# A change to a kernel

A Trainium2 kernel in raw Bass. Each change is traced through the code before it is run; then its result is given, and at the end why.

## The inputs

From the reference program:

~~~python
D_MODEL = 1024
BATCH = 1
SEQ = 256
DEPTH = 2
RMS_EPS = 1e-6
L2_EPS = 1e-6
NEG_INF = -1e30
DN_HEADS = 4
DN_HEAD_DIM = 128
DN_WIDTH = DN_HEADS * DN_HEAD_DIM
DN_CONV = 4
DN_CHUNK = 64
SC_GROUPS = 4
SC_WIDTH = SC_GROUPS * 128
SC_CONV = 3
SWA_Q_HEADS = 16
SWA_KV_HEADS = 2
SWA_HEAD_DIM = 64
SWA_WINDOW = 128
SWA_BLOCK = 128
FFN_DIM = 3584
N_EXPERTS = 8
TOP_K = 2
EXPERT_DIM = 3584
EVEN_IN_SIZES = (DN_WIDTH, DN_WIDTH, DN_WIDTH,
                 DN_WIDTH,
                 DN_HEADS, DN_HEADS,
                 SC_WIDTH, SC_WIDTH, SC_WIDTH)
EVEN_IN = sum(EVEN_IN_SIZES)
EVEN_MIX = DN_WIDTH + SC_WIDTH
ODD_IN_SIZES = (SWA_Q_HEADS * SWA_HEAD_DIM, SWA_KV_HEADS * SWA_HEAD_DIM, SWA_KV_HEADS * SWA_HEAD_DIM)
ODD_IN = sum(ODD_IN_SIZES)
ODD_MIX = SWA_Q_HEADS * SWA_HEAD_DIM
kernel_name = "hybrid_deltanet_shortconv_swa_moe"
_drawn_inputs = setup_inputs
def setup_inputs(seed: int = 0) -> dict:
    key = jax.random.key(seed)
    ks = iter(jax.random.split(key, 32))
    f32 = jnp.float32
    ne = (DEPTH + 1) // 2
    no = DEPTH // 2
    def dense(shape, fan_in):
        return jax.random.normal(next(ks), shape, f32) * (fan_in ** -0.5)
    def gain(shape):
        return 1.0 + 0.05 * jax.random.normal(next(ks), shape, f32)
    x = jax.random.normal(next(ks), (BATCH, SEQ, D_MODEL), f32)
    a_init = jax.random.uniform(next(ks), (ne, DN_HEADS), f32, 1.0, 16.0)
    dt = jnp.exp(jax.random.uniform(next(ks), (ne, DN_HEADS), f32,
                                    float(np.log(1e-3)), float(np.log(1e-1))))
    return {
        "x": x,
        "ev_norm1": gain((ne, D_MODEL)),
        "ev_w_in": dense((ne, D_MODEL, EVEN_IN), D_MODEL),
        "ev_conv_qkv": dense((ne, DN_CONV, 3 * DN_WIDTH), DN_CONV),
        "ev_a_log": jnp.log(a_init),
        "ev_dt_bias": dt + jnp.log(-jnp.expm1(-dt)),
        "ev_o_norm": gain((ne, DN_HEAD_DIM)),
        "ev_conv_sc": dense((ne, SC_CONV, SC_WIDTH), SC_CONV),
        "ev_w_out": dense((ne, EVEN_MIX, D_MODEL), EVEN_MIX),
        "ev_norm2": gain((ne, D_MODEL)),
        "ev_ffn_w1": dense((ne, D_MODEL, FFN_DIM), D_MODEL),
        "ev_ffn_w3": dense((ne, D_MODEL, FFN_DIM), D_MODEL),
        "ev_ffn_w2": dense((ne, FFN_DIM, D_MODEL), FFN_DIM),
        "od_norm1": gain((no, D_MODEL)),
        "od_w_in": dense((no, D_MODEL, ODD_IN), D_MODEL),
        "od_q_norm": gain((no, SWA_HEAD_DIM)),
        "od_k_norm": gain((no, SWA_HEAD_DIM)),
        "od_sinks": 0.5 * jax.random.normal(next(ks), (no, SWA_Q_HEADS), f32),
        "od_w_out": dense((no, ODD_MIX, D_MODEL), ODD_MIX),
        "od_norm2": gain((no, D_MODEL)),
        "od_router": dense((no, D_MODEL, N_EXPERTS), D_MODEL),
        "od_moe_w1": dense((no, N_EXPERTS, D_MODEL, EXPERT_DIM), D_MODEL),
        "od_moe_w3": dense((no, N_EXPERTS, D_MODEL, EXPERT_DIM), D_MODEL),
        "od_moe_w2": dense((no, N_EXPERTS, EXPERT_DIM, D_MODEL), EXPERT_DIM),
    }
def setup_inputs(seed=0):
    import zlib
    import numpy as np
    out = dict(_drawn_inputs(seed))
    spreads = {}
    factors = {'od_q_norm': 2.837, 'od_k_norm': 2.747, 'od_sinks': 16.594}
    for name, (base, spread) in spreads.items():
        noise = np.random.default_rng([zlib.crc32(name.encode()), seed]).standard_normal(out[name].shape)
        drawn = base * np.exp(spread * noise) if base else spread * noise
        out[name] = __import__('jax').numpy.asarray(drawn.astype(out[name].dtype))
    for name, factor in factors.items():
        out[name] = (out[name] * factor).astype(out[name].dtype)
    return out
~~~

## The kernel

This version passes the check below. Parts that the changes do not touch are left out, as marked.

~~~python
from contextlib import ExitStack
import numpy as np
import concourse.bass as bass
from concourse import mybir
F32 = mybir.dt.float32
F32R = mybir.dt.float32r
I32 = mybir.dt.int32
ALU = mybir.AluOpType
ACT = mybir.ActivationFunctionType
AX = mybir.AxisListType
P = 128
D = 1024
T = 256
TT = T // P
KD = D // P
H = 4
GW = 512
F = 3584
NF = F // GW
FC = GW // P
NE = 8
CAP = P
QH, KVH, HD = 16, 2, 64
GRP = QH // KVH
UNIT = KD * GW
HALF = UNIT // 2
NS = 3
EPS = 1e-6
NEG = -1e30
LEVELS = 7
U_Q, U_K, U_V, U_CG, U_XIN, U_BG, U_Z, U_OUT0, U_FFN = 0, 1, 2, 3, 4, 5, 6, 7, 9
# ... lines 32 to 34 left out
U_MOE = U_ROUTER + 1
U_PASS = 3 * NF * NE
EVEN_COL = {U_Q: 0, U_K: 512, U_V: 1024, U_Z: 1536, U_BG: 2056, U_CG: 2568, U_XIN: 3080}
C_ID, C_UI, C_US, C_ONE, C_IOTA, C_MAIN = 0, 128, 256, 384, 512, 640
# ... lines 39 to 57 left out
def band(t, k, n):
    return t[:, 0:k * n].rearrange("p (k n) -> p k n", k=k)
def build_program(nc, a, out, upto=4, dbg=None):
    with ExitStack() as ctx:
        def sb(name, shape, dt=F32):
            return ctx.enter_context(nc.sbuf_tensor(name, shape, dt))
        def sem(names):
            return [ctx.enter_context(nc.semaphore(n)) for n in names.split()]
        raw = [sb(f"raw{s}", [P, UNIT]) for s in range(NS)]
# ... lines 67 to 78 left out
        ident, upper, strict, ones, iota = (cst[:, c:c + P] for c in (C_ID, C_UI, C_US, C_ONE, C_IOTA))
        def view(t, at, *shape):
            v = t[:, at:at + int(np.prod(shape))]
            if len(shape) == 1:
                return v
            names = "abcd"[:len(shape)]
            return v.rearrange(f"p ({' '.join(names)}) -> p {' '.join(names)}",
                               **{k: s for k, s in zip(names[1:], shape[1:])})
        def ar(at, *shape):
            return view(arena, at, *shape)
        def sm(at, *shape):
            return view(small, at, *shape)
        def over_heads(x, n=H):
            return x.unsqueeze(1).to_broadcast([P, n, x.shape[1]])
        def along(x, n):
            return x.unsqueeze(2).to_broadcast([P, x.shape[1], n])
        xn = ar(0, TT, D)
# ... lines 96 to 117 stand in the diff
        kT = ar(5120, KVH, T)
        masks = ar(5632, 2, P)
        hsq = ar(5888, TT, QH + KVH, HD)
        prob = [ar(5888 + 1024 * n, 1024) for n in range(2)]
# ... lines 122 to 133 left out
        beta, gdec, Gc = sm(24, TT, H), sm(32, TT, H), sm(40, TT, H)
        pre, ey, eb, t4, t5, t6 = (sm(48 + 8 * n, TT, H) for n in range(6))
        kd, kg = sm(96, H), sm(100, H)
        alog, dtb, onorm = sm(104, H), sm(108, H), sm(112, 1)
# ... lines 138 to 143 left out
        ps = [ctx.enter_context(nc.psum_tensor(f"ps{n}", [P, GW], F32)) for n in range(8)]
        H1, H3, TP, Y = ps[0:2], ps[2:4], ps[4:6], ps[6:8]
        def heads(t):
            return t[:, :].rearrange("p (h i) -> p h i", i=P)
        def pairs(t):
            return t[:, :].rearrange("p (k t) -> p k t", k=2)
        raw_full = sem("raw_full0 raw_full1 raw_full2")
        hi_ready, lo_ready, unit_used = sem("hi_ready lo_ready unit_used")
        dve_step, act_step = sem("dve_step act_step")
        x_in, cst_in, par_in, wab_in, lev_in, gain_in, x_again, mask_in = sem(
            "x_in cst_in par_in wab_in lev_in gain_in x_again mask_in")
        n_sq, n_ms, n_rt, xn_ready, hT_ps, hThi_ready, hT_ready = sem(
            "n_sq n_ms n_rt xn_ready hT_ps hThi_ready hT_ready")
        out_ps, out_added = sem("out_ps out_added")
        sil_ready, a_ready, aT_ps, aThi_ready, aTlo_ready, y_done, y_added = sem(
            "sil_ready a_ready aT_ps aThi_ready aTlo_ready y_done y_added")
        steps = {"dve": 0, "act": 0}
        def linker(eng, name, s):
            def link(ins):
                steps[name] += 1
                ins.then_inc(s, 1)
                eng.wait_ge(s, steps[name])
            return link
        def load(sp, u, s, dst, src):
            if not (isinstance(u, int) and u < NS):
                sp.wait_ge(lo_ready, 2 * (u - NS + 1))
            sp.dma_start(dst, src).then_inc(raw_full[s], 16)
# ... lines 171 to 177 left out
        def split_lo(dve, u, s, size=UNIT, halves=(0, 1)):
            for h in halves:
                part = slice(h * size // 2, (h + 1) * size // 2)
                dve.wait_ge(hi_ready, 2 * u + h + 1)
                dve.tensor_tensor(wlo[s][:, part], raw[s][:, part], whi[s][:, part].bitcast(F32),
                                  ALU.subtract).then_inc(lo_ready, 1)
        def hi_u(act, u, size=UNIT):
            split_hi(act, u, u % NS, u // NS, size)
        def lo_u(dve, u, size=UNIT):
            split_lo(dve, u, u % NS, size)
# ... lines 188 to 191 left out
        def tokens_by_columns(pe, u, to, tile, n=GW, s=None, left=None, fresh=None):
# ... lines 193 to 202 left out
        def act_norm(act, n, src, between=()):
# ... lines 204 to 214 left out
        def dve_norm(dve, n, link, before=(), between=()):
# ... lines 216 to 228 left out
        def dve_transposed(dve, n0):
            for b in range(4):
                dve.wait_ge(hThi_ready, n0 + b + 1)
                dve.tensor_tensor(hTlo[:, 2 * b:2 * b + 2, :], pairs(ps[b]),
                                  hThi[:, 2 * b:2 * b + 2, :].bitcast(F32), ALU.subtract).then_inc(hT_ready, 1)
# ... lines 234 to 253 left out
        w1f, w3f = (a[n][0].rearrange("(k p) n -> p k n", p=P) for n in ("ev_ffn_w1", "ev_ffn_w3"))
# ... lines 255 to 257 left out
        def ffn_col(w):
            return lambda i: w[:, :, bass.ds(i * GW, GW)]
        def moe_col(w, e):
            return lambda i: w[bass.ds(e, 1), :, :, bass.ds(i * GW, GW)].rearrange("e p k n -> p (e k) n")
# ... lines 262 to 271 stand in the diff
            with sp.Fori(2, NF) as i:
                load(sp, u0 + 3 * i - 1, 2, band(raw[2], KD, GW), w1(i))
                load(sp, u0 + 3 * i, 0, band(raw[0], KD, GW), w3(i))
                load(sp, u0 + 3 * i + 1, 1, band(raw[1], FC, D), w2(i - 1))
            load(sp, u0 + 3 * NF - 1, 2, band(raw[2], FC, D), w2(NF - 1))
        def act_silu(act, tiles, u, g):
# ... lines 278 to 280 left out
            for t in range(tiles):
                act.activation(sil[:, t, :], H1[t][:, :], ACT.Silu).then_inc(sil_ready, 1)
        def act_aT(act, tiles, g):
            for t in range(tiles):
                act.wait_ge(aT_ps, g + t + 1)
                act.copy(aThi[:, t], TP[t][:, :].rearrange("p (c i) -> p c i", c=FC)).then_inc(aThi_ready, 1)
# ... lines 287 to 291 left out
        def dve_aT(dve, tiles, g):
            for t in range(tiles):
                dve.wait_ge(aThi_ready, g + t + 1)
                dve.tensor_tensor(aTlo[:, t], TP[t][:, :].rearrange("p (c i) -> p c i", c=FC),
                                  aThi[:, t].bitcast(F32), ALU.subtract).then_inc(aTlo_ready, 1)
        def pe_up(pe, u, s, to, tiles, left=None, fresh=None):
# ... lines 298 to 313 left out
        (pads, wab_hi, wab_lo, ab_done, proj_taken, gates_in, gates_exp, g_ready, gc_ps,
         conv_done, silu_done, l2_sq, l2_ps, l2_ms, l2_rt, l2_done, row_ready, row_ps, eG_ready,
         diff_ready, dec_exp, nat_ps, nat_ready, kk_ps, kk_taken, qdec_ready, tri_init, aoff_ready,
         m1_ps, m1_ready, upd_ps, T_ready, B_ready, u_ps, u_ready, s1_ps, s1_ready, ws_ps, vnew_ready,
         o_ps, o_sq, o_ssq, o_ms, o_rt, mix_ready, mix_hi, mix_lo) = sem(
            "pads wab_hi wab_lo ab_done proj_taken gates_in gates_exp g_ready gc_ps "
            "conv_done silu_done l2_sq l2_ps l2_ms l2_rt l2_done row_ready row_ps eG_ready "
# ... lines 321 to 337 stand in the diff
                act.dma_start(gain, a["ev_norm1"].to_broadcast([P, D])).then_inc(gain_in, 16)
                act.dma_start(wab.rearrange("p (k n) -> p k n", k=KD),
                              column_block(a["ev_w_in"][0], 4 * GW, 2 * H)).then_inc(wab_in, 16)
                act.dma_start(small[:, 104:320], a["params"]).then_inc(par_in, 16)
                act_norm(act, 0, (x_in, 16))
                act.wait_ge(wab_in, 16)
                act.copy(wabhi[:, :], wab).then_inc(wab_hi, 1)
                for u in (U_Q, U_K, U_V):
                    hi_u(act, u)
                act.wait_ge(xn_ready, 2)
                act.dma_start(lev, a["consts"][:, C_LEV:C_MASK].rearrange("p (n i) -> p n i", i=P)).then_inc(lev_in, 16)
# ... lines 349 to 355 stand in the diff
                act.activation(alog, alog, ACT.Exp).then_inc(gates_exp, 1)
                act.wait_ge(pads, 1)
                for n in range(3):
                    take(n, conv_in[n][:, :, 3:3 + T])
# ... lines 360 to 410 stand in the diff
                    act.copy(hThi[:, 4 * n:4 * n + 4, :], x).then_inc(mix_hi, 1)
                act.dma_start(gain, a["ev_norm2"].to_broadcast([P, D])).then_inc(gain_in, 16)
                for u in (U_FFN, U_FFN + 1):
                    hi_u(act, u)
            @block.vector
            def _(dve):
# ... lines 417 to 422 left out
                dve.tensor_tensor(wablo[:, :], wab, wabhi[:, :].bitcast(F32), ALU.subtract).then_inc(wab_lo, 1)
                lo_u(dve, U_Q)
                dve.wait_ge(ab_done, 1)
                dve.tensor_copy(ab_chan, ps[1][0:2 * H, 0:T]).then_inc(ab_rows, 1)
# ... lines 427 to 446 left out
                link(dve.scalar_tensor_tensor(gdec, t6, -1.0, over_heads(alog, TT), ALU.mult, ALU.mult))
                link(dve.tensor_scalar(eb, eb, 1.0, None, ALU.add))
                dve.reciprocal(beta, eb).then_inc(g_ready, 1)
                dve.wait_ge(gc_ps, 1)
# ... lines 451 to 456 stand in the diff
                    steps["dve"] += H
                    dve.wait_ge(dve_step, steps["dve"])
                    for j in range(1, taps):
                        for c in range(H):
                            ins = dve.scalar_tensor_tensor(dst[:, c, :], src[:, c, j:j + T], w[:, c, j:j + 1],
                                                           dst[:, c, :], ALU.mult, ALU.add)
                            if j < taps - 1:
                                ins.then_inc(dve_step, 1)
                        if j < taps - 1:
                            steps["dve"] += H
                            dve.wait_ge(dve_step, steps["dve"])
                    return ins
                for n, x in enumerate((Q, K, V)):
                    dve.wait_ge(proj_taken, 2 * n + 2)
                    conv(x, conv_in[n], convw[:, H * n:H * n + H], 4).then_inc(conv_done, 1)
                    if n < 2:
                        lo_u(dve, U_XIN + n)
                dve.wait_ge(proj_taken, 8)
                dve.wait_ge(unit_used, 5)
                for b in range(2):
# ... lines 477 to 562 stand in the diff
                                      ALU.subtract).then_inc(mix_lo, 1)
                lo_u(dve, U_FFN)
                dve.wait_ge(x_again, 16)
                for n in range(4):
# ... lines 567 to 569 left out
                    dve.wait_ge((out_ps, unit_used)[t], (h + 1, U_OUT0 + h + 1)[t])
                    x = xres[:, t, h * GW:h * GW + GW]
                    dve.tensor_tensor(x, x, ps[n][:, :], ALU.add).then_inc(out_added, 1)
            @block.tensor
            def _(pe):
# ... lines 575 to 579 left out
                for k in range(KD):
                    ins = product(pe, ps[1][0:2 * H, 0:T], wh[:, k], wl[:, k], hThi[:, k, :], hTlo[:, k, :],
                                  k == 0, k == KD - 1)
                ins.then_inc(ab_done, 1)
# ... lines 584 to 599 stand in the diff
                    ins = pe.transpose(ps[0][:, t * 2 * H:(t + 1) * 2 * H], ab_chan[:, t * P:t * P + P],
                                       ident[0:2 * H, 0:2 * H])
                ins.then_inc(ab_done, 1)
                project(1)
                pe.wait_ge(g_ready, 1)
# ... lines 605 to 688 stand in the diff
                    for t in range(TT):
                        ins = tokens_by_columns(pe, u, ps[2 * h + t][:, :], t)
                        ins.then_inc((out_ps, unit_used)[t], 1)
        if upto >= 2:
          with nc.Block() as block:
            u0, n0 = U_FFN, U_FFN // NS
# ... lines 695 to 704 left out
            def _(act):
                act_norm(act, 1, (out_added, 4))
                act_silu(act, TT, u0, 0)
                with act.Fori(1, NF) as i:
                    w1, w3, w2 = unit_of(i)
# ... lines 710 to 721 left out
            def _(dve):
# ... lines 723 to 737 left out
                def step(i, last):
                    w1, w3, w2 = unit_of(i)
# ... lines 740 to 759 left out
            def _(pe):
# ... lines 761 to 773 left out
                def step(i):
                    w1, w3, w2 = unit_of(i)
# ... lines 776 to 788 left out
        if upto >= 3:
# ... lines 790 to 792 left out
          with nc.Block() as block:
# ... lines 794 to 799 left out
            def _(act):
# ... lines 801 to 823 left out
                for j in range(8):
# ... lines 825 to 827 left out
                    for h in range(4):
                        hh = 4 * g + h
                        at = place(h) * keys
# ... lines 831 to 927 left out
            def _(pe):
# ... lines 929 to 948 left out
                def scores(j):
# ... lines 950 to 952 left out
                    for h in range(4):
                        hh = 4 * g + h
                        rows = slice(HD * (hh % 2), HD * (hh % 2) + HD)
                        keys = P * (1 + t)
                        at = (h // 2) * keys
# ... lines 958 to 969 left out
                def values(j):
# ... lines 971 to 974 left out
                    for h in range(4):
                        hh = 4 * g + h
                        to = ps[6 + hh // 8][:, (hh % 8) * HD:(hh % 8) * HD + HD]
# ... lines 978 to 1011 left out
        if upto >= 4:
          GATHER = [H1[1], H3[1]]
          SCATTER = [H1[1], H3[1], H1[1], H3[1]]
# ... lines 1015 to 1019 left out
          with nc.Block() as block:
            out_t = out[0].rearrange("(t p) d -> p t d", p=P)
            def units(q, e, i):
                u0 = U_MOE + U_PASS * q + 3 * NF * e
# ... lines 1024 to 1068 left out
            def _(act):
# ... lines 1070 to 1080 left out
                def step(q, e, i, before_w3=None, before_aT=None, split_w1=True):
                    n0 = uses(q, e)
                    w1, w3, w2 = units(q, e, i)
# ... lines 1084 to 1122 left out
            def _(dve):
# ... lines 1124 to 1202 left out
                def step(q, e, i, first=None, scat=None, after_gate=None):
                    w1, w3, w2 = units(q, e, i)
# ... lines 1205 to 1231 left out
                def moe(q):
                    n0 = NE * q
# ... lines 1234 to 1254 left out
            def _(pe):
# ... lines 1256 to 1294 left out
                def scatter(n, part):
# ... lines 1296 to 1298 left out
                    for j in part:
# ... lines 1300 to 1302 left out
                        to = SCATTER[j][:, :]
# ... lines 1304 to 1353 left out
    row = lambda v: np.broadcast_to(np.asarray(v).reshape(1, -1), (P, np.asarray(v).size))
# ... lines 1355 to 1372 left out
~~~

## The check

Each version is built for the chip and then run in the instruction-level simulator with its race detector on. The run must end, and the outputs must be finite and agree with the reference within bounds. A version can fail by a data race, a semaphore race, a deadlock, NaN or inf, wrong values, a read of memory that it has not written, or a refusal by the build. The simulator fills memory that was never written with NaN and refuses most reads of bytes that still belong to an earlier tile.

## Change 1, to the kernel above

~~~diff
--- before.py
+++ after.py
@@ -96,22 +96,24 @@
         gain = ar(2048, D)
         Q, K, V = ar(0, H, T), ar(1024, H, T), ar(2048, H, T)
         conv_in = [ar(3072 + H * (3 + T) * n, H, 3 + T) for n in range(3)]
-        l2 = ar(3072, 2, GW)
+        sq = [ar(6180, H, T), ar(3072, H, T)]
         KN = ar(3072, 2, H, P)
         Vn = ar(4096, TT, H, P)
-        attnT = ar(5120, TT, H, P)
+        attnT = view(raw[0], 0, TT, H, P)
+        Achunk = view(raw[0], TT * GW, TT, H, P)
         zs = ar(6180, H, T)
         ysc = ar(7204, H, T)
         cgx = ar(8228, H, 2 + T)
-        Achunk = [ar(2048, H, P), ar(2560, H, P)]
-        Tm, Bm = ar(8228, H, P), ar(8740, H, P)
-        Aoff, M1 = ar(9252, H, P), ar(9764, H, P)
         osq = ar(8228, 2, GW)
         S1 = ar(1024, H, P)
         wT = ar(1536, H, P)
         lev = xres[:, 0, 0:LEVELS * P].rearrange("p (n i) -> p n i", i=P)
         rowbuf = [xres[:, 1, n * GW:(n + 1) * GW].rearrange("p (h i) -> p h i", h=H) for n in range(2)]
-        eG = rowbuf[1]
+        Tm, Bm = (ar(8228, H, P), ar(2048, H, P)), (ar(8740, H, P), ar(2560, H, P))
+        Aoff, M1 = (ar(9252, H, P), ar(5120, H, P)), (ar(9764, H, P), rowbuf[0])
+        eG = ar(5632, H, P)
+        rr = sm(320, 2, TT, H)
+        bk, so, so2, om, orr = (sm(336 + 8 * n, TT, H) for n in range(5))
         qkv = ar(0, TT, D + 2 * KVH * HD)
         qT = ar(2560, KD, T)
         kdup = ar(4608, TT, KVH, 2, HD)
@@ -262,10 +264,11 @@
         ffn_down = lambda i: w2f[bass.ds(i, 1)].rearrange("b p c n -> p (b c) n")
         def moe_down(e):
             return lambda i: w2m[bass.ds(e * NF + i, 1)].rearrange("b p c n -> p (b c) n")
-        def first_loads(sp, u0, w1, w3):
-            load(sp, u0, 0, band(raw[0], KD, GW), w1(0))
-            load(sp, u0 + 1, 1, band(raw[1], KD, GW), w3(0))
-            load(sp, u0 + 2, 2, band(raw[2], KD, GW), w1(1))
+        def first_loads(sp, u0, w1, w3, order=(0, 1, 2)):
+            for n in order:
+                load(sp, u0 + n, n, band(raw[n], KD, GW), (w1(0), w3(0), w1(1))[n])
+                if order[0] and n == 2:
+                    sp.wait_ge(o_ps, 2)
         def swiglu_loads(sp, u0, w1, w3, w2):
             load(sp, u0 + 3, 0, band(raw[0], KD, GW), w3(1))
             load(sp, u0 + 4, 1, band(raw[1], FC, D), w2(0))
@@ -321,17 +324,22 @@
             "diff_ready dec_exp nat_ps nat_ready kk_ps kk_taken qdec_ready tri_init aoff_ready "
             "m1_ps m1_ready upd_ps T_ready B_ready u_ps u_ready s1_ps s1_ready ws_ps vnew_ready "
             "o_ps o_sq o_ssq o_ms o_rt mix_ready mix_hi mix_lo")
-        PROJ = [ps[4:6], ps[6:8]]
+        PROJ = [ps[4:6], ps[6:8], ps[0:2]]
+        O = [ps[4], ps[6]]
         ab_chan = ar(9400 + KD * 2 * H, T)[0:2 * H]
         ab_rows, = sem("ab_rows")
+        BANKS = [0, 1, 0, 1, 0, 1, 2]
         PAIR = [slice(0, 2), slice(2, 4)]
+        NAT = [4, 5, 2, 3]
+        BLOCKS = [(t, b) for t in range(TT) for b in range(2)]
+        brow_taken, = sem("brow_taken")
         with nc.Block() as block:
             @block.sync
             def _(sp):
                 sp.dma_start(xres[:, :, :], a["x"][0].rearrange("(t p) d -> p t d", p=P)).then_inc(x_in, 16)
                 for u in range(U_FFN):
                     load(sp, u, u % NS, *even_unit(u))
-                first_loads(sp, U_FFN, ffn_col(w1f), ffn_col(w3f))
+                first_loads(sp, U_FFN, ffn_col(w1f), ffn_col(w3f), order=(1, 2, 0))
             @block.scalar
             def _(act):
                 act.dma_start(cst[:, :], a["consts"][:, 0:C_MAIN]).then_inc(cst_in, 16)
@@ -349,7 +357,7 @@
                 def take(n, dst):
                     act.wait_ge(unit_used, n + 1)
                     for b in range(2):
-                        act.copy(dst[:, PAIR[b], :], pairs(PROJ[n % 2][b])).then_inc(proj_taken, 1)
+                        act.copy(dst[:, PAIR[b], :], pairs(PROJ[BANKS[n]][b])).then_inc(proj_taken, 1)
                 act.wait_ge(gates_in, 1)
                 act.activation(ey, ey, ACT.Exp).then_inc(gates_exp, 1)
                 act.activation(eb, eb, ACT.Exp).then_inc(gates_exp, 1)
@@ -360,51 +368,46 @@
                     hi_u(act, U_CG + n)
                 take(3, cgx[:, :, 2:2 + T])
                 hi_u(act, U_Z)
-                for n, x in enumerate((Q, K, V)):
+                for n, x in enumerate((Q, K)):
                     act.wait_ge(conv_done, n + 1)
                     act.activation(x, x, ACT.Silu).then_inc(silu_done, 1)
+                for n, x in enumerate((Q, K)):
+                    act.wait_ge(silu_done, n + 1)
+                    act.activation(sq[n], x, ACT.Square).then_inc(l2_sq, 1)
+                act.wait_ge(conv_done, 3)
+                act.activation(V, V, ACT.Silu).then_inc(silu_done, 1)
+                for t in range(TT):
+                    act.wait_ge(diff_ready, t + 1)
+                    act.activation(attnT[:, t], attnT[:, t], ACT.Exp).then_inc(dec_exp, 1)
+                act.activation(kd, kd, ACT.Exp).then_inc(dec_exp, 1)
+                act.activation(kg, Gc[:, 1, :], ACT.Exp).then_inc(dec_exp, 1)
+                act.wait_ge(l2_ms, 1)
+                act.activation(rr, rr, ACT.Sqrt).then_inc(l2_rt, 1)
+                act.activation(eG, heads(ps[3]), ACT.Exp).then_inc(eG_ready, 1)
+                for u in (U_OUT0, U_OUT0 + 1):
+                    hi_u(act, u)
                 act.wait_ge(unit_used, 7)
                 for b in range(2):
-                    act.activation(zs[:, PAIR[b], :], pairs(PROJ[0][b]), ACT.Silu).then_inc(proj_taken, 1)
-                for n, x in enumerate((Q, K)):
-                    act.wait_ge(silu_done, n + 1)
-                    if n:
-                        act.wait_ge(l2_done, 1)
-                    act.activation(l2.rearrange("p a b -> p (a b)"), x.rearrange("p h t -> p (h t)"),
-                                   ACT.Square).then_inc(l2_sq, 1)
-                    act.wait_ge(l2_ms, n + 1)
-                    act.activation(l2, l2, ACT.Sqrt).then_inc(l2_rt, 1)
-                for t in range(TT):
-                    act.wait_ge(diff_ready, t + 1)
-                    act.activation(attnT[:, t], attnT[:, t], ACT.Exp).then_inc(dec_exp, 1)
-                    if t == 0:
-                        act.activation(kd, kd, ACT.Exp).then_inc(dec_exp, 1)
-                        act.activation(kg, Gc[:, 1, :], ACT.Exp).then_inc(dec_exp, 1)
-                act.wait_ge(row_ps, 4)
-                act.activation(eG, heads(ps[1]), ACT.Exp).then_inc(eG_ready, 1)
-                for u in (U_OUT0, U_OUT0 + 1):
-                    hi_u(act, u)
-                for t in range(TT):
-                    for n in range(LEVELS):
-                        for b in range(2):
-                            act.wait_ge(m1_ps, 2 * (LEVELS * t + n) + b + 1)
-                            act.copy(M1[:, PAIR[b]], heads(ps[b])[:, 0:2]).then_inc(m1_ready, 1)
-                    if t == 0:
-                        act.wait_ge(u_ps, 1)
-                        act.copy(Vn[:, 0], heads(ps[6])).then_inc(u_ready, 1)
-                        act.wait_ge(s1_ps, 1)
-                        act.copy(S1, heads(ps[7])).then_inc(s1_ready, 1)
+                    act.activation(zs[:, PAIR[b], :], pairs(PROJ[2][b]), ACT.Silu).then_inc(proj_taken, 1)
+                for t, b in BLOCKS:
+                    act.wait_ge(tri_init, 2 * t + b + 1)
+                    act.copy(Tm[t][:, PAIR[b]], heads(ps[4 + 2 * t + b])[:, PAIR[0]]).then_inc(T_ready, 1)
+                for n in range(1, LEVELS):
+                    for t, b in BLOCKS:
+                        act.wait_ge(m1_ps, 4 * (n - 1) + 2 * t + b + 1)
+                        act.copy(M1[t][:, PAIR[b]], heads(ps[2 * t + b])[:, PAIR[0]]).then_inc(m1_ready, 1)
+                act.wait_ge(u_ps, 1)
+                act.copy(Vn[:, 0], heads(ps[0])).then_inc(u_ready, 1)
                 act.wait_ge(u_ps, 3)
-                act.copy(wT, heads(ps[7])).then_inc(u_ready, 1)
-                act.copy(Vn[:, 1], heads(ps[6])).then_inc(u_ready, 1)
+                act.copy(wT, heads(ps[2])).then_inc(u_ready, 1)
+                act.wait_ge(s1_ps, 1)
+                act.copy(S1, heads(ps[3])).then_inc(s1_ready, 1)
                 for t in range(TT):
                     act.wait_ge(o_ps, t + 1)
-                    act.activation(osq[:, t, :], ps[2 + t][:, :], ACT.Square).then_inc(o_sq, 1)
-                act.wait_ge(o_ms, 2)
-                act.activation(osq, osq, ACT.Sqrt).then_inc(o_rt, 1)
-                act.wait_ge(eG_ready, 1)
-                act.wait_ge(qdec_ready, 1)
-                act.wait_ge(aoff_ready, 4 * LEVELS)
+                    act.activation(osq[:, t, :], O[t][:, :], ACT.Square).then_inc(o_sq, 1)
+                    act.wait_ge(o_ms, t + 1)
+                    act.activation(om[:, t, :], om[:, t, :], ACT.Sqrt).then_inc(o_rt, 1)
+                act.wait_ge(row_ps, 6)
                 act.dma_start(xres[:, :, :], a["x"][0].rearrange("(t p) d -> p t d", p=P)).then_inc(x_again, 16)
                 act.wait_ge(mix_ready, 2)
                 for n, x in enumerate((Q, ysc)):
@@ -451,6 +454,10 @@
                 dve.wait_ge(g_ready, 1)
                 link(dve.tensor_copy(Gc, ps[0][:, 32:32 + 2 * H].rearrange("p (t n) -> p t n", t=TT)))
                 lo_u(dve, U_CG)
+                def row(n, src, tri):
+                    dve.tensor_tensor(rowbuf[n % 2], over_heads(tri), along(src, P), ALU.mult).then_inc(row_ready, 1)
+                for t in range(TT):
+                    row(t, gdec[:, t, :], upper)
                 def conv(dst, src, w, taps):
                     for c in range(H):
                         dve.tensor_scalar(dst[:, c, :], src[:, c, 0:T], w[:, c, 0:1], None, ALU.mult).then_inc(dve_step, 1)
@@ -477,86 +484,103 @@
                     x = cgx[:, PAIR[b], 2:2 + T]
                     dve.tensor_tensor(x, x, pairs(PROJ[0][b]), ALU.mult).then_inc(proj_taken, 1)
                 lo_u(dve, U_Z)
+                dve.wait_ge(lo_ready, 2 * U_Z + 2)
+                for t in range(TT):
+                    dve.wait_ge(row_ps, t + 1)
+                    link(dve.tensor_tensor(attnT[:, t], heads(ps[2 + t]), along(Gc[:, t, :], P), ALU.subtract))
+                    if t == 0:
+                        link(dve.tensor_tensor(kd, heads(ps[2])[:, :, P - 1], Gc[:, 0, :], ALU.subtract))
+                    dve.tensor_scalar(attnT[:, t], attnT[:, t], 0.0, None, ALU.min).then_inc(diff_ready, 1)
+                dve.wait_ge(l2_ps, 1)
+                dve.tensor_scalar(rr, ps[0][:, 64:64 + 4 * H].rearrange("p (a t h) -> p a t h", a=2, t=TT), EPS, None,
+                                  ALU.add).then_inc(l2_ms, 1)
                 dve.wait_ge(proj_taken, 10)
                 link(conv(ysc, cgx, scw, 3))
+                dve.wait_ge(l2_rt, 1)
+                link(dve.reciprocal(rr, rr))
+                rq, rk = rr[:, 0], rr[:, 1]
+                link(dve.tensor_tensor(bk, beta, rk, ALU.mult))
+                for t in range(TT):
+                    row(t, bk[:, t, :], ident)
+                dve.wait_ge(dec_exp, 4)
+                link(dve.tensor_tensor(kg, kg, beta[:, 1, :], ALU.mult))
+                link(dve.tensor_tensor(kg, kg, rk[:, 1, :], ALU.mult))
+                link(dve.tensor_tensor(kd, kd, rk[:, 0, :], ALU.mult))
+                link(dve.tensor_scalar(so, rq, float(P) ** -0.5, None, ALU.mult))
+                link(dve.tensor_tensor(so2, so, so, ALU.mult))
+                link(dve.tensor_scalar(so2, so2, 1.0 / P, None, ALU.mult))
+                for t in range(TT):
+                    link(dve.tensor_tensor(attnT[:, t], attnT[:, t], over_heads(upper), ALU.mult))
+                    link(dve.tensor_tensor(attnT[:, t], attnT[:, t], along(rk[:, t, :], P), ALU.mult))
+                    link(dve.tensor_tensor(Achunk[:, t], attnT[:, t], over_heads(strict), ALU.mult))
                 dve.wait_ge(unit_used, 6)
                 for b in range(2):
                     x = ysc[:, PAIR[b], :]
                     dve.tensor_tensor(x, x, pairs(PROJ[1][b]), ALU.mult).then_inc(proj_taken, 1)
-                for n, x in enumerate((Q, K)):
-                    dve.wait_ge(l2_ps, 2 * n + 2)
-                    for b in range(2):
-                        ins = dve.tensor_scalar(l2[:, b, :], ps[2 * n + b][:, :], EPS, None, ALU.add)
-                    ins.then_inc(l2_ms, 1)
-                    dve.wait_ge(l2_rt, n + 1)
-                    link(dve.reciprocal(l2, l2))
-                    dve.scalar_tensor_tensor(x.rearrange("p h t -> p (h t)"), x.rearrange("p h t -> p (h t)"),
-                                             float(P) ** -0.5 if n == 0 else 1.0,
-                                             l2.rearrange("p a b -> p (a b)"), ALU.mult, ALU.mult).then_inc(l2_done, 1)
-                for n in range(4):
-                    src, tri = ((gdec, upper), (beta, ident))[n // 2]
-                    if n >= 2:
-                        dve.wait_ge(row_ps, n - 1)
-                    dve.tensor_tensor(rowbuf[n % 2], over_heads(tri), along(src[:, n % 2, :], P),
-                                      ALU.mult).then_inc(row_ready, 1)
-                for t in range(TT):
-                    dve.wait_ge(row_ps, t + 1)
-                    link(dve.tensor_tensor(attnT[:, t], heads(ps[t]), along(Gc[:, t, :], P), ALU.subtract))
-                    if t == 0:
-                        link(dve.tensor_tensor(kd, heads(ps[0])[:, :, P - 1], Gc[:, 0, :], ALU.subtract))
-                    dve.tensor_scalar(attnT[:, t], attnT[:, t], 0.0, None, ALU.min).then_inc(diff_ready, 1)
-                dve.wait_ge(dec_exp, 3)
-                link(dve.tensor_tensor(kg, kg, beta[:, 1, :], ALU.mult))
+                for t in range(TT):
+                    dve.wait_ge(row_ps, 3 + t)
+                    dve.tensor_tensor(Achunk[:, t], heads(ps[t]), Achunk[:, t], ALU.mult).then_inc(brow_taken, 1)
                 for n, (dst, scale) in enumerate(((KN[:, 0], kd), (KN[:, 1], kg), (Vn[:, 0], beta[:, 0, :]),
                                                   (Vn[:, 1], beta[:, 1, :]))):
                     dve.wait_ge(nat_ps, n + 1)
-                    dve.tensor_tensor(dst, heads(ps[4 + n]), along(scale, P), ALU.mult).then_inc(nat_ready, 1)
-                dve.wait_ge(row_ps, 4)
-                for t in range(TT):
-                    dve.wait_ge(dec_exp, 1 if t == 0 else 4)
-                    link(dve.tensor_tensor(attnT[:, t], attnT[:, t], over_heads(upper), ALU.mult))
+                    dve.tensor_tensor(dst, heads(ps[NAT[n]]), along(scale, P), ALU.mult).then_inc(nat_ready, 1)
+                dve.wait_ge(brow_taken, 2)
+                dve.wait_ge(lev_in, 16)
+                def off(n, t, b):
+                    return dve.tensor_tensor(Aoff[t][:, PAIR[b]], Achunk[:, t, PAIR[b]], over_heads(lev[:, n], 2),
+                                             ALU.mult)
+                for t in range(TT):
+                    dve.wait_ge(kk_ps, 2 * t + 1)
+                    link(dve.tensor_tensor(Achunk[:, t], heads(ps[NAT[2 * t]]), Achunk[:, t], ALU.mult))
+                    for b in range(2):
+                        link(off(0, t, b))
+                        dve.tensor_tensor(Bm[t][:, PAIR[b]], over_heads(ident, 2), Aoff[t][:, PAIR[b]],
+                                          ALU.subtract).then_inc(B_ready, 1)
+                for t in range(TT):
                     dve.wait_ge(kk_ps, 2 * t + 2)
-                    link(dve.tensor_tensor(Achunk[t], heads(ps[4 + 2 * t]), attnT[:, t], ALU.mult))
-                    link(dve.tensor_tensor(Achunk[t], heads(ps[2 + t]), Achunk[t], ALU.mult))
-                    link(dve.tensor_tensor(Achunk[t], Achunk[t], over_heads(strict), ALU.mult))
-                    dve.tensor_tensor(attnT[:, t], heads(ps[5 + 2 * t]), attnT[:, t], ALU.mult).then_inc(kk_taken, 1)
+                    dve.tensor_tensor(attnT[:, t], heads(ps[NAT[2 * t + 1]]), attnT[:, t], ALU.mult).then_inc(kk_taken, 1)
+                for t, b in BLOCKS:
+                    dve.wait_ge(B_ready, 2 * t + b + 1)
+                    off(1, t, b).then_inc(aoff_ready, 1)
                 dve.wait_ge(eG_ready, 1)
                 dve.tensor_tensor(Q[:, :, P:T], Q[:, :, P:T], eG, ALU.mult).then_inc(qdec_ready, 1)
-                for u in (U_OUT0, U_OUT0 + 1):
-                    lo_u(dve, u)
-                dve.wait_ge(lev_in, 16)
-                for t in range(TT):
-                    if t:
-                        dve.wait_ge(u_ps, 1)
-                    dve.tensor_copy(Tm, over_heads(ident)).then_inc(T_ready, 2)
-                    dve.tensor_copy(Bm, over_heads(ident)).then_inc(B_ready, 2)
-                    for n in range(LEVELS):
-                        j = LEVELS * t + n
-                        for b in range(2):
-                            if j:
-                                dve.wait_ge(m1_ps, 2 * (j - 1) + b + 1)
-                            dve.tensor_tensor(Aoff[:, PAIR[b]], Achunk[t][:, PAIR[b]], over_heads(lev[:, n], 2),
-                                              ALU.mult).then_inc(aoff_ready, 1)
-                        for b in range(2):
-                            dve.wait_ge(upd_ps, 2 * j + b + 1)
-                            dve.wait_ge(T_ready, 2 * (j + t) + b + 1 if n else 2 * (j + t) + 2)
-                            dve.tensor_tensor(Tm[:, PAIR[b]], Tm[:, PAIR[b]], heads(ps[2 + b])[:, 0:2],
+                for n in range(1, LEVELS):
+                    if n < LEVELS - 1:
+                        for t, b in BLOCKS:
+                            dve.wait_ge(m1_ps, 4 * (n - 1) + 2 * t + b + 1)
+                            off(n + 1, t, b).then_inc(aoff_ready, 1)
+                    if 2 <= n <= 5:
+                        u = U_OUT0 + n // 4
+                        split_lo(dve, u, u % NS, halves=(n % 2,))
+                    for t, b in BLOCKS:
+                        j = 4 * (n - 1) + 2 * t + b
+                        dve.wait_ge(upd_ps, j + 1)
+                        if n < LEVELS - 1:
+                            dve.wait_ge(T_ready, j + 1)
+                            dve.tensor_tensor(Tm[t][:, PAIR[b]], Tm[t][:, PAIR[b]], heads(ps[4 + 2 * t + b])[:, PAIR[0]],
                                               ALU.subtract).then_inc(T_ready, 1)
-                            dve.wait_ge(B_ready, 2 * (j + t) + b + 1 if n else 2 * (j + t) + 2)
-                            dve.tensor_tensor(Bm[:, PAIR[b]], Bm[:, PAIR[b]], heads(ps[4 + b])[:, 0:2],
-                                              ALU.subtract).then_inc(B_ready, 1)
+                        dve.wait_ge(B_ready, j + 1)
+                        dve.tensor_tensor(Bm[t][:, PAIR[b]], Bm[t][:, PAIR[b]], heads(ps[4 + 2 * t + b])[:, PAIR[1]],
+                                          ALU.subtract).then_inc(B_ready, 1)
+                dve.wait_ge(u_ps, 2)
+                link(dve.tensor_copy(Vn[:, 1], heads(ps[1])))
                 dve.wait_ge(ws_ps, 1)
-                dve.wait_ge(u_ready, 3)
-                dve.tensor_tensor(Vn[:, 1], Vn[:, 1], heads(ps[0]), ALU.subtract).then_inc(vnew_ready, 1)
+                dve.tensor_tensor(Vn[:, 1], Vn[:, 1], heads(ps[5]), ALU.subtract).then_inc(vnew_ready, 1)
+                dve.wait_ge(proj_taken, 14)
                 for t in range(TT):
                     dve.wait_ge(o_ssq, t + 1)
-                    dve.tensor_scalar(osq[:, t, :], ps[4 + t][:, :], 1.0 / P, EPS, ALU.mult, ALU.add).then_inc(o_ms, 1)
-                dve.wait_ge(o_rt, 1)
-                link(dve.reciprocal(osq, osq))
-                for t in range(TT):
-                    link(dve.tensor_tensor(osq[:, t, :], osq[:, t, :], ps[2 + t][:, :], ALU.mult))
-                    dve.scalar_tensor_tensor(Q[:, :, t * P:t * P + P], osq[:, t, :].rearrange("p (h i) -> p h i", h=H),
-                                             onorm, zs[:, :, t * P:t * P + P], ALU.mult, ALU.mult).then_inc(mix_ready, 1)
+                    link(dve.tensor_tensor(om[:, t, :], ps[7][:, t * H:t * H + H], so2[:, t, :], ALU.mult))
+                    dve.tensor_scalar(om[:, t, :], om[:, t, :], EPS, None, ALU.add).then_inc(o_ms, 1)
+                    x = Q[:, :, t * P:t * P + P]
+                    link(dve.scalar_tensor_tensor(x, heads(O[t]), onorm, zs[:, :, t * P:t * P + P], ALU.mult, ALU.mult))
+                    dve.wait_ge(o_rt, t + 1)
+                    link(dve.reciprocal(orr[:, t, :], om[:, t, :]))
+                    link(dve.tensor_tensor(orr[:, t, :], orr[:, t, :], so[:, t, :], ALU.mult))
+                    row(t, orr[:, t, :], ident)
+                for t in range(TT):
+                    dve.wait_ge(row_ps, 5 + t)
+                    x = Q[:, :, t * P:t * P + P]
+                    dve.tensor_tensor(x, x, heads(ps[t]), ALU.mult).then_inc(mix_ready, 1)
                 for n, x in enumerate((Q, ysc)):
                     dve.wait_ge(mix_hi, n + 1)
                     dve.tensor_tensor(hTlo[:, 4 * n:4 * n + 4, :], x, hThi[:, 4 * n:4 * n + 4, :].bitcast(F32),
@@ -584,16 +608,21 @@
                 def project(n):
                     u = n
                     if n >= 2:
-                        pe.wait_ge(proj_taken, 2 * (n - 1))
+                        pe.wait_ge(proj_taken, 2 * (n - 1) if n < U_Z else 2 * n)
                     wh, wl = band(whi[u % NS], KD, GW), band(wlo[u % NS], KD, GW)
                     pe.wait_ge(lo_ready, 2 * u + 2)
                     for c in range(H):
                         ch = slice(c * P, c * P + P)
-                        to = pairs(PROJ[n % 2][c // 2])[:, c % 2, :]
+                        to = pairs(PROJ[BANKS[n]][c // 2])[:, c % 2, :]
                         for k in range(KD):
                             ins = product(pe, to, wh[:, k, ch], wl[:, k, ch], hThi[:, k, :], hTlo[:, k, :],
                                           k == 0, k == KD - 1)
                     ins.then_inc(unit_used, 1)
+                def rows(n0, bank):
+                    for n in range(TT):
+                        pe.wait_ge(row_ready, n0 + n + 1)
+                        pe.matmul(ps[bank + n][:, :], ones, rowbuf[n].rearrange("p h i -> p (h i)"), start=True,
+                                  stop=True).then_inc(row_ps, 1)
                 project(0)
                 pe.wait_ge(ab_rows, 1)
                 for t in range(TT):
@@ -605,84 +634,99 @@
                 for t in range(TT):
                     ins = pe.matmul(ps[0][:, 32 + t * H:32 + t * H + H], upper, gdec[:, t, :], start=True, stop=True)
                 ins.then_inc(gc_ps, 1)
-                for n in range(2, 7):
+                for n in range(2, 5):
                     project(n)
+                    if n == 3:
+                        rows(0, 2)
                 for n in range(2):
                     pe.wait_ge(l2_sq, n + 1)
-                    for b in range(2):
-                        pe.matmul(ps[2 * n + b][:, :], ones, l2[:, b, :], start=True, stop=True).then_inc(l2_ps, 1)
-                pe.wait_ge(l2_done, 2)
-                for n in range(4):
-                    pe.wait_ge(row_ready, n + 1)
-                    pe.matmul(ps[n][:, :], ones, rowbuf[n % 2].rearrange("p h i -> p (h i)"), start=True,
-                              stop=True).then_inc(row_ps, 1)
-                pe.wait_ge(proj_taken, 14)
+                    for t in range(TT):
+                        for h in range(H):
+                            at = 64 + (n * TT + t) * H + h
+                            ins = pe.matmul(ps[0][:, at:at + 1], sq[n][:, h, t * P:t * P + P], ones[:, 0:1],
+                                            start=True, stop=True)
+                ins.then_inc(l2_ps, 1)
+                project(5)
+                pe.wait_ge(proj_taken, 10)
+                pe.wait_ge(eG_ready, 1)
                 pe.wait_ge(silu_done, 3)
                 for n in range(4):
                     t = n % 2
                     for h in range(H):
-                        ins = pe.transpose(heads(ps[4 + n])[:, h, :], (K, V)[n // 2][:, h, t * P:t * P + P], ident)
+                        ins = pe.transpose(heads(ps[NAT[n]])[:, h, :], (K, V)[n // 2][:, h, t * P:t * P + P], ident)
                     ins.then_inc(nat_ps, 1)
-                pe.wait_ge(nat_ready, 4)
+                rows(2, 0)
                 for n in range(4):
+                    pe.wait_ge(nat_ready, n + 1)
                     t = n // 2
                     tok = slice(t * P, t * P + P)
                     for h in range(H):
-                        ins = pe.matmul(heads(ps[4 + n])[:, h, :], K[:, h, tok], (K, Q)[n % 2][:, h, tok],
+                        ins = pe.matmul(heads(ps[NAT[n]])[:, h, :], K[:, h, tok], (K, Q)[n % 2][:, h, tok],
                                         start=True, stop=True)
                     ins.then_inc(kk_ps, 1)
+                pe.wait_ge(brow_taken, 2)
+                project(6)
                 pe.wait_ge(kk_taken, 2)
-                pe.wait_ge(eG_ready, 1)
-                for t in range(TT):
-                    for n in range(LEVELS):
-                        j = LEVELS * t + n
-                        for b in range(2):
-                            pe.wait_ge(aoff_ready, 2 * j + b + 1)
-                            pe.wait_ge(T_ready, 2 * (j + t) + 2 + (b if n else 0) - (1 if n else 0))
+                for t, b in BLOCKS:
+                    pe.wait_ge(B_ready, 2 * t + b + 1)
+                    for h in range(2):
+                        ins = pe.transpose(heads(ps[4 + 2 * t + b])[:, h, :], Bm[t][:, 2 * b + h], ident)
+                    ins.then_inc(tri_init, 1)
+                pe.wait_ge(proj_taken, 14)
+                for n in range(1, LEVELS):
+                    for t, b in BLOCKS:
+                        j = 4 * (n - 1) + 2 * t + b
+                        pe.wait_ge(aoff_ready, j + 1)
+                        pe.wait_ge(T_ready, j + 1)
+                        for h in range(2):
+                            ins = pe.matmul(heads(ps[2 * t + b])[:, h, :], Aoff[t][:, 2 * b + h], Tm[t][:, 2 * b + h],
+                                            start=True, stop=True)
+                        ins.then_inc(m1_ps, 1)
+                    for t, b in BLOCKS:
+                        j = 4 * (n - 1) + 2 * t + b
+                        pe.wait_ge(m1_ready, j + 1)
+                        pe.wait_ge(B_ready, j + 1)
+                        if n < LEVELS - 1:
                             for h in range(2):
-                                ins = pe.matmul(heads(ps[b])[:, h, :], Aoff[:, 2 * b + h], Tm[:, 2 * b + h],
-                                                start=True, stop=True)
-                            ins.then_inc(m1_ps, 1)
-                        for b in range(2):
-                            pe.wait_ge(m1_ready, 2 * j + b + 1)
-                            pe.wait_ge(B_ready, 2 * (j + t) + 2 + (b if n else 0) - (1 if n else 0))
-                            for h in range(2):
-                                pe.matmul(heads(ps[2 + b])[:, h, :], Bm[:, 2 * b + h], M1[:, 2 * b + h],
+                                pe.matmul(heads(ps[4 + 2 * t + b])[:, h, :], Bm[t][:, 2 * b + h], M1[t][:, 2 * b + h],
                                           start=True, stop=True)
-                            for h in range(2):
-                                ins = pe.matmul(heads(ps[4 + b])[:, h, :], M1[:, 2 * b + h], Bm[:, 2 * b + h],
-                                                start=True, stop=True)
-                            ins.then_inc(upd_ps, 1)
-                    pe.wait_ge(B_ready, 2 * (LEVELS + 1) * (t + 1))
-                    if t:
-                        pe.wait_ge(s1_ready, 1)
+                        for h in range(2):
+                            ins = pe.matmul(heads(ps[4 + 2 * t + b])[:, 2 + h, :], M1[t][:, 2 * b + h], Bm[t][:, 2 * b + h],
+                                            start=True, stop=True)
+                        ins.then_inc(upd_ps, 1)
+                for t in range(TT):
+                    pe.wait_ge(B_ready, 4 * (LEVELS - 1) + 2 * t + 2)
                     for h in range(H):
-                        ins = pe.matmul(heads(ps[6])[:, h, :], Bm[:, h], Vn[:, t, h], start=True, stop=True)
+                        ins = pe.matmul(heads(ps[t])[:, h, :], Bm[t][:, h], Vn[:, t, h], start=True, stop=True)
                     ins.then_inc(u_ps, 1)
-                    if t == 0:
-                        pe.wait_ge(u_ready, 1)
-                        for h in range(H):
-                            ins = pe.matmul(heads(ps[7])[:, h, :], KN[:, 0, h], Vn[:, 0, h], start=True, stop=True)
-                        ins.then_inc(s1_ps, 1)
                 for h in range(H):
-                    ins = pe.matmul(heads(ps[7])[:, h, :], KN[:, 1, h], Bm[:, h], start=True, stop=True)
+                    ins = pe.matmul(heads(ps[2])[:, h, :], KN[:, 1, h], Bm[1][:, h], start=True, stop=True)
                 ins.then_inc(u_ps, 1)
+                pe.wait_ge(u_ready, 1)
                 for h in range(H):
-                    ins = pe.matmul(heads(ps[2])[:, h, :], Vn[:, 0, h], attnT[:, 0, h], start=True, stop=True)
+                    ins = pe.matmul(heads(ps[3])[:, h, :], KN[:, 0, h], Vn[:, 0, h], start=True, stop=True)
+                ins.then_inc(s1_ps, 1)
+                for h in range(H):
+                    ins = pe.matmul(heads(O[0])[:, h, :], Vn[:, 0, h], attnT[:, 0, h], start=True, stop=True)
                 ins.then_inc(o_ps, 1)
                 pe.wait_ge(u_ready, 2)
+                pe.wait_ge(s1_ready, 1)
                 for h in range(H):
-                    ins = pe.matmul(heads(ps[0])[:, h, :], wT[:, h], S1[:, h], start=True, stop=True)
+                    ins = pe.matmul(heads(ps[5])[:, h, :], wT[:, h], S1[:, h], start=True, stop=True)
                 ins.then_inc(ws_ps, 1)
                 pe.wait_ge(vnew_ready, 1)
                 pe.wait_ge(qdec_ready, 1)
                 for h in range(H):
-                    pe.matmul(heads(ps[3])[:, h, :], S1[:, h], Q[:, h, P:T], start=True, stop=False)
-                    ins = pe.matmul(heads(ps[3])[:, h, :], Vn[:, 1, h], attnT[:, 1, h], start=False, stop=True)
+                    pe.matmul(heads(O[1])[:, h, :], S1[:, h], Q[:, h, P:T], start=True, stop=False)
+                    ins = pe.matmul(heads(O[1])[:, h, :], Vn[:, 1, h], attnT[:, 1, h], start=False, stop=True)
                 ins.then_inc(o_ps, 1)
                 for t in range(TT):
                     pe.wait_ge(o_sq, t + 1)
-                    pe.matmul(ps[4 + t][:, :], ones, osq[:, t, :], start=True, stop=True).then_inc(o_ssq, 1)
+                    for h in range(H):
+                        ins = pe.matmul(ps[7][:, t * H + h:t * H + h + 1], osq[:, t, h * P:h * P + P], ones[:, 0:1],
+                                        start=True, stop=True)
+                    ins.then_inc(o_ssq, 1)
+                rows(4, 0)
                 pe.wait_ge(mix_lo, 2)
                 for h in range(2):
                     u = U_OUT0 + h
~~~

### Trace

1. Inventory, in diff order.
 - Views: `sq`, `attnT` and `Achunk` (now in `raw[0]`), paired `Tm/Bm/Aoff/M1`, `eG` in the arena, and `rr`…`orr` in `small`.
 - `first_loads` gets an order and a wait on `o_ps`.
 - `PROJ` gains banks 0,1; `O`, `BANKS`, `NAT`, `BLOCKS` and `brow_taken` are new.
 - ScalarE: squares to `sq`, earlier exps, one small Sqrt, `T_ready` copies, `M1` per block, `om` Sqrt, `x_again` behind `row_ps` 6.
 - VectorE: early `row`, decay in `raw[0]`, `rr` scales, level 0 done directly, two interleaved solves, `om`/`orr`.
 - TensorE: `project` wait and banks, `rows`, column matmuls, transposes of `Bm`, new tail.

2. Does `raw[0]` belong to anyone else while `attnT` (0..1023) and `Achunk` (1024..2047) live there? Unit 6 is the previous tenant. `dve.wait_ge(lo_ready, 2 * U_Z + 2)` waits for 14, the last subtract of unit 6, itself behind the `hi_ready` copies. The next tenant is unit 9. With order (1,2,0) SP loads unit 10 at `lo_ready` 16, unit 11 at 18, waits `o_ps` 2, then loads unit 9. The last `attnT` read is the matmul that raises `o_ps` to 2. The last `Achunk` read is `off(6,…)`, upstream through `aoff_ready`. Both ends close.

3. Projection banks are 4-5, 6-7, 4-5, 6-7, 4-5, 6-7, 0-1. Project 2 waits `proj_taken` 2, 3 waits 4, 4 waits 6, 5 waits 8, and 6 waits 12. VectorE raises 9 and 10 after its wait for 8, then 11 and 12 after `unit_used` 6. ScalarE's 13 and 14 need `unit_used` 7, behind TensorE's wait for 12. The two incrementers cannot mix around a waited value.

4. Can the early rows collide? `row(0/1)` writes `xres[:,1]` after normalization has consumed x. `rows(0, 2)` fills banks 2,3. VectorE reads them through linked subtracts before `diff_ready` 2; ScalarE reads bank 3 for `eG` after `l2_ms`, later than those reads. Bank 3 therefore never has two readers at once. TensorE rewrites banks 2,3 only after `eG_ready` 1. `eG` at 5632..6143 covers old `conv_in[2]` (5144..6179), whose reads end at `conv_done` 3, waited for before V's Silu.

5. Norm sums: `sq[0]` is 6180..7203 (later `zs`) and `sq[1]` is 3072..4095 (later `KN`). `sq[1]` is written after K's Silu, hence after Q's convolution read that range. Sums land in bank 0 columns 64..79, exactly the 16 columns `rr` reads as (a t h). `zs` is written after `unit_used` 7 and `KN` after `nat_ps` 1, both later than the column matmuls.

6. Is there a cycle around project 5? ScalarE's split of unit 8 needs `whi[2]` free of unit 5; TensorE runs project 5 straight after the sums, before asking for `eG_ready`, and its `lo_ready` 12 comes from earlier VectorE work. `eG` needs only diffs and `l2_ms`. The exact waits in `split_hi` are left out; nothing printed makes a cycle.

7. Natural layout and products. Transposes go K0→4, K1→5, V0→2, V1→3; destinations `KN0, KN1, Vn0, Vn1` match `NAT`. Products wait for `nat_ready` n+1 per bank and give K0K0→4, K0Q0→5, K1K1→2, K1Q1→3; the readers use `NAT[2t]` and `NAT[2t+1]`. `rows(2, 0)` writes banks 0,1 after `row_ready` 3,4, which follows the `rr` read. Project 6 reuses them after `brow_taken` 2.

8. Algebra: `attnT` carries decay times rk of the key, and `Achunk` adds beta times rk of the query row. `kd` and `kg` carry rk. Raw Q leaves rq·P^-0.5 for `so`; `so2` is its square over P, and `orr` multiplies the inverse root by `so`. The epsilon is added to the scaled mean. The values agree with the old ones.

9. Level 0: from identity, the old update gave B = I − Aoff and T its transpose. The new code subtracts, then transposes into banks 4..7. Bank 5 is covered by `kk_taken` 2, banks 6,7 by `proj_taken` 12. `Bm[1]` (2560..3071) overwrites V after `nat_ps` 4. `Tm[1]` follows `tri_init`. `Bm[0]` and `Tm[0]` cover `cgx`, whose convolution is linked.

10. Counts of the solve. Initial `B_ready` and `T_ready` reach 4; level n brings 4n+1..4n+4. At n=1, block (0,0): j=0, waits of 1. At n=3, block (1,0): j=10, waits of 11, level 2's value for that block. At n=6, block (1,1): j=23, waits of 24, with `T_ready` ending at 24 because level 6 makes no T. `aoff_ready` reaches 24, from `off(1)` to `off(6)`. Final waits are 26 and 28; the total is 28.

11. Does `T_ready` have a semaphore race, with ScalarE giving 1..4 and VectorE the rest? VectorE's first increment needs `upd_ps` 1, and TensorE reaches that only after all four level-1 products waited up to `T_ready` 4. The suspicion closes.

12. Bank reuse: m1 in bank 2t+b is rewritten one level later, after `m1_ready`. The update bank is rewritten after `B_ready` j+1, raised by VectorE's last read of it. At n=1 the transposes in it were copied out before `T_ready`. From `off(2)` on, `Aoff[t]` is overwritten only after `m1_ps`. `M1[1]` is `rowbuf[0]`, free since `row_ps` 3. Splits at n=2..5 cover unit 7 halves 0,1 and unit 8 halves 0,1.

13. Tail. u uses banks 0,1, w uses 2, S1 uses 3, O uses 4 and 6, ws uses 5. Old readers are covered by `m1_ready` 24, `B_ready` 26/28 and `u_ready` 1. `osq` covers `Tm[0]` and `Bm[0]`, both finished by `o_ps` 1. Bank 7: VectorE's linked read of columns 0..3 precedes `o_ms` 1; ScalarE's second Square follows it, and `o_sq` 2 gates TensorE's columns 4..7. Neither collision nor cycle appears. Bank 4 is read by ScalarE, then by VectorE after `o_ssq` 1.

14. `rows(4, 0)` reuses banks 0,1 after both u copies. `row_ps` 6 precedes the `xres` reload, with `lev` and `M1[1]` finished. Output products in banks 0..3 wait for `mix_lo` 2, after the last `mix_ready` reads.

15. Legality: each VectorE operation has at most one PSUM tensor input, column matmuls are 128×128 by 128×1 in fp32, and `scalar_tensor_tensor` takes `onorm` as [P,1]. The new views in `small` end at column 375; its width is on a left-out line.

16. The riskiest new access is the decay data in `raw[0]`, closed by `lo_ready` 14 in front and `sp.wait_ge(o_ps, 2)` behind. No printed line leads to a failure, so the forecast is a pass, with the unseen width of `small` as the remaining doubt.

Verdict before the run: it passes the check (chance of passing: 85 in 100).

### Result

The version passed the check.

## Why change 1 passed

A near version failed with a data race:

~~~text
RaceCondition: Single-core race (core 0)
READ(raw0) without proper synchronization with prior op WRITE(raw0) which is DVE instruction #138, but this READ is only synchronized with DVE instructions through #137.
Prior Instruction I-483 : DVE TensorTensor wait:S[dve_step]>=84 out=[dt.float32@raw0_set+1536:[[4096, 128], [1, 512]]] in=[dt.float32@raw0_set+512:[[4096, 128], [1, 512]], dt.float32@cst_set+256:[[640, 128], [0, 4], [1, 128]]] op=AluOpType.mult  update:S[dve_step]++1
[cut]
~~~

From that version to this one:

~~~diff
--- before.py
+++ after.py
@@ -513,6 +513,5 @@
                     link(dve.tensor_tensor(attnT[:, t], attnT[:, t], over_heads(upper), ALU.mult))
                     link(dve.tensor_tensor(attnT[:, t], attnT[:, t], along(rk[:, t, :], P), ALU.mult))
-                    dve.tensor_tensor(Achunk[:, t], attnT[:, t], over_heads(strict), ALU.mult).then_inc(dve_step, 1)
-                    steps["dve"] += 1
+                    link(dve.tensor_tensor(Achunk[:, t], attnT[:, t], over_heads(strict), ALU.mult))
                 dve.wait_ge(unit_used, 6)
                 for b in range(2):
~~~

The easiest place to break is the strict-masked decay in `Achunk`, which VectorE writes and reads back itself. Bank-row reads are gated by `dve.wait_ge(row_ps, 3 + t)`. That count follows `row_ready`, raised before the `Achunk` writes, so it orders nothing about them. `unit_used` does not either.

In this version `link(dve.tensor_tensor(Achunk[:, t], attnT[:, t], over_heads(strict), ALU.mult))` increments `dve_step` and makes VectorE wait for that count. The near version incremented and counted, but did not wait. For t = 0, the next `link` waited for a total that included it. For t = 1, no later `dve_step` wait preceded the next use.

The message names the writer: output `raw0_set+1536`, which is 1024 + 512, `Achunk[:, 1]`; its own wait is 84. The read is unnamed. Likely it is `dve.tensor_tensor(Achunk[:, t], heads(ps[t]), Achunk[:, t], ALU.mult)` at t = 1.

The deciding rule, from the message, is that a same-engine read on VectorE needs a wait or an explicit drain covering its writer's completion. The Trainium skill's VectorE page also says DRAIN does not make a read-after-write safe, but that one intervening VectorE operation removed its measured stale reads. Two `ysc` multiplies and the t = 0 product stand between here, so harm on a chip from the near version is unsettled and not run.

The trace in hindsight. The forecast was right, but no step tested the pair that the near version broke. Step 2 closed the tenancy of `raw[0]` and step 8 its algebra; neither asked whether the last `Achunk` write completes before VectorE reads it back. The trace supported the pass mainly through steps 2, 3, 10 and 11, whose counts recompute.

Step 9 is false in "`Bm[0]` and `Tm[0]` cover `cgx`": `cgx` spans 8228 to 9259 and `Bm[0]` ends at 9251, so the last 8 columns lie under `Aoff[0]`. The linked convolution protects them too.

Step 6 rested on left-out waits in `split_hi`, step 15 on the unseen width of `small`. The pass settles both doubts for the build and simulator.

To carry over. When a chain of same-engine VectorE steps is rewritten, check that each result read back later, above all the last trip's, has a wait or an explicit drain covering its completion; waits on another engine's earlier work do not order it for the checker.
